# A change to a kernel

A Trainium2 kernel in raw Bass. Each change is traced through the code before it is run; then its result is given, and at the end why.

## The inputs

From the reference program:

~~~python
D_MODEL = 1024
BATCH = 1
SEQ = 256
DEPTH = 2
N_A = DEPTH // 2
N_B = DEPTH - N_A
CONV_W = 3
N_HEADS = 8
HEAD_DIM = D_MODEL // N_HEADS
BLOCK = 256
TOPK = 3
Q_CHUNK = 32
ROT_DIM = HEAD_DIM // 4
ROPE_THETA = 500000.0
MEM_LEN = 256
MEM_HEADS = 4
MEM_HEAD_DIM = D_MODEL // MEM_HEADS
D_FF = ((8 * D_MODEL + 3 * 256 - 1) // (3 * 256)) * 256
EPS = 1e-6
DEPTH_2 = 1
DN_HEADS = 8
DN_HEAD_DIM = 128
DN_WIDTH = DN_HEADS * DN_HEAD_DIM
CONV_K = 5
CHUNK = 64
MLA_HEADS = 8
Q_LORA = 512
KV_LORA = 256
NOPE_DIM = 128
ROPE_DIM = 64
V_DIM = 128
QK_DIM = NOPE_DIM + ROPE_DIM
MLA_WIDTH = MLA_HEADS * V_DIM
ROPE_THETA_2 = 10000.0
Q_BLOCK = 128
N_EXPERTS = 16
CAPACITY_FACTOR = 2
D_EXPERT = 1024
N_BRANCHES = 2
N_MOD = 6
IN_SPLITS = (3 * DN_WIDTH,
             DN_WIDTH,
             2 * DN_HEADS,
             2 * DN_HEADS,
             Q_LORA,
             KV_LORA,
             ROPE_DIM,
             N_BRANCHES * D_MODEL)
N_IN = sum(IN_SPLITS)
def setup_inputs(seed=0):
    out = dict(first_inputs(seed))
    for name, value in second_inputs(seed + 1).items():
        if name != "x":
            out[name + "_2"] = value
    return out
def setup_inputs(seed=0):
    import zlib
    import numpy as np
    out = dict(_drawn_inputs(seed))
    spreads = {}
    factors = {'norm_mem': 8.0,
     'norm_memkv': 8.0,
     'norm_ffn': 3.278,
     'norm_final': 2.714,
     'kv_norm': 8.0,
     'b_mod_2': 4.165,
     'g_mix_2': 5.612,
     'a_log_2': 2.745,
     'dn_o_gain_2': 8.0,
     'q_gain_2': 8.0,
     'w_uq_2': 3.131,
     'kv_gain_2': 8.0,
     'g_ffn_2': 5.005}
    for name, (base, spread) in spreads.items():
        noise = np.random.default_rng([zlib.crc32(name.encode()), seed]).standard_normal(out[name].shape)
        drawn = base * np.exp(spread * noise) if base else spread * noise
        out[name] = __import__('jax').numpy.asarray(drawn.astype(out[name].dtype))
    for name, factor in factors.items():
        out[name] = (out[name] * factor).astype(out[name].dtype)
    return out
~~~

## The kernel

This version passes the check below. Parts that the changes do not touch are left out, as marked.

~~~python
import math
import concourse.bass as bass
import numpy as np
from concourse import mybir
ALU = mybir.AluOpType
ACT = mybir.ActivationFunctionType
F32 = mybir.dt.float32
F32R = mybir.dt.float32r
I32 = mybir.dt.int32
AX_X = mybir.AxisListType.X
P = 128
EPS = 1e-6
RING = 4
# ... lines 14 to 16 left out
BANK = 512
SEQ = 256
D = 1024
KT = D // P
# ... lines 21 to 38 left out
class Queue:
    def __init__(self, sem, chain):
        self.sem, self.n, self.ops = sem, 0, []
        self.chain, self.links = chain, 0
    def do(self, fn, *after):
        self.n += 1
        def run(e):
            for sem, value in after:
                e.wait_ge(sem, value)
            fn(e).then_inc(self.sem, 1)
        self.ops.append(run)
        return (self.sem, self.n)
    def raw(self, fn):
        self.ops.append(fn)
class Chain:
    def __init__(self, e, sem, base):
        self.e, self.sem, self.base, self.k = e, sem, base, 0
    def link(self, ins):
        self.k += 1
        ins.then_inc(self.sem, 1)
        self.e.wait_ge(self.sem, self.base + self.k)
    def link_but_one(self, ins, last=False):
        self.k += 1
        ins.then_inc(self.sem, 1)
        if self.k > 1:
            self.e.wait_ge(self.sem, self.base + self.k - (0 if last else 1))
def build(nc, A, out):
    sbuf_at = {}
    top = [0]
    def place(name, shape, dt, offset=None):
        size = 4 * int(np.prod(shape[1:]))
        if offset is None:
            offset = top[0]
            top[0] += (size + 31) // 32 * 32
        sbuf_at[name] = offset
        return nc.alloc_sbuf_tensor_at(name, list(shape), dt, offset=BASE + offset)
    BASE = (nc.sbuf_base + 63) // 64 * 64
    S = {n: nc.alloc_semaphore(n) for n in (
# ... lines 77 to 79 left out
    raw_in = [nc.alloc_semaphore(f"raw_in{s}") for s in range(RING)]
# ... lines 81 to 86 left out
    G = bank[:4]
    X = bank[4:]
# ... lines 89 to 92 left out
    ident = place("ident", [P, P], F32)
# ... lines 94 to 108 left out
    F0 = top[0]
# ... lines 110 to 123 left out
    def finish(rows_done, rows):
        stored = nc.alloc_semaphore("stored")
# ... lines 126 to 155 left out
        (dst, src), = parts
# ... lines 157 to 161 left out
    def load_chunks(n, source, base, beside=None):
        def run(e):
            def one(c, u):
                slot = (base + u) % RING
                m = base + c
                e.wait_ge(S["chunk_used"], m + 1)
# ... lines 168 to 177 left out
    def hi_split(e, m, slot):
# ... lines 179 to 181 left out
        e.wait_ge(S["chunk_used"], m + 1)
        w = width_of(m)
        e.activation(whi[slot][:, 0:w], raw[slot][:, 0:w], ACT.Copy).then_inc(S["hi_ready"], 1)
    def lo_split(e, m, slot):
        e.wait_ge(S["hi_ready"], m + 1)
        e.wait_ge(S["chunk_used"], m + 1)
# ... lines 188 to 193 left out
    def gemm(n, source, pe_chunk, act_chunk=None, dve_chunk=None, ready=(), act_ready=(),
# ... lines 195 to 208 left out
        def run_pe(e):
            for sem, value in ready:
                if (sem, value) not in tiles_of:
                    e.wait_ge(sem, value)
            def one(c, u):
                slot = (base + u) % RING
                first = isinstance(c, int) and c == 0
# ... lines 216 to 223 left out
                pe_chunk(e, c, (u + b0) % RING, slot).then_inc(S["chunk_used"], 1)
# ... lines 225 to 233 left out
        def runner(split, chunk, waits, sem, evbase, links, chain):
            def run(e):
                def one(c, u):
                    splits(e, c, u, split)
                    if chunk is not None:
                        if isinstance(c, int) and c == 0:
                            for s_, v_ in waits:
                                e.wait_ge(s_, v_)
                        e.wait_ge(S["chunk_used"], RING + base + c + 1)
                        ch = Chain(e, chain[0], chain[1] + c * links)
                        chunk(e, c, (u + b0) % RING, ch).then_inc(sem, 1)
                        assert ch.k == links, (ch.k, links)
                if chunk is not None and n >= 2 * RING:
                    for s_, v_ in waits:
                        e.wait_ge(s_, v_)
# ... lines 249 to 261 left out
    def chunk_in_parts(source, parts, bk=None, act_chunk=None, dve_chunk=None, act_ready=(), dve_ready=(), dve_links=0, by_dve=False, split_at=0, beside=None, apart=False):
# ... lines 263 to 282 left out
        def run_last(e):
            parts[-1](e, bk, slot).then_inc(S["chunk_used"], 1)
        def run_act(e):
            for w in act_ready:
                e.wait_ge(*w)
            e.wait_ge(S["chunk_used"], RING + base + 1)
            act_chunk(e, 0, bk, None).then_inc(S["act_evac"], 1)
        def run_dve(e):
            for w in dve_ready:
                e.wait_ge(*w)
            e.wait_ge(S["chunk_used"], RING + base + 1)
# ... lines 294 to 297 left out
        for i, part in enumerate(parts[1:-1], 1):
# ... lines 299 to 323 left out
    def fm_chunk(bh, bl, width=256, kts=KT):
        fs = width // P
# ... lines 326 to 354 left out
    def fm_part(bh, bl, f, ks=range(KT), width=256):
        def part(e, u, slot):
# ... lines 357 to 363 left out
        return part
    def tm_part(bh, bl, t, ks=range(KT), width=256):
        def part(e, u, slot):
            xs = slice(t * P, (t + 1) * P)
# ... lines 368 to 374 left out
        return part
    def tm_pairs(bh, bl, pairs, width=256):
        def part(e, u, slot):
            for t, k in pairs:
                xs = slice(t * P, (t + 1) * P)
# ... lines 380 to 385 left out
        return part
# ... lines 387 to 389 left out
    def copy_tm(dst, width=256, first=0):
        return lambda e, c, u, ch: e.activation(
            dst[:, :, bass.ds(first + c * width, width)],
            G[u][:, 0:TT * width].rearrange("p (t n) -> p t n", t=TT), ACT.Copy)
    def add_tm(dst, width=256):
# ... lines 395 to 401 left out
    vat, r = {}, 0
    for n_, k_ in VROWS:
        vat[n_] = r
# ... lines 405 to 411 stand in the diff
    mix_in = nc.alloc_semaphore("first_gain_in")
    x_in = nc.alloc_semaphore("x_in")
    pos_in = nc.alloc_semaphore("positions_in")
    ang = place("ang", [P, 4, SEQ], F32, offset=sbuf_at["a_hi"] + 16384)
    pos_f = place("pos_f", [P, 2, SEQ], F32, offset=sbuf_at["a_hi"] + 20480)
    angles = place("angles", [P, 4, SEQ], F32, offset=sbuf_at["a_lo"] + 16384)
    pos_i = place("pos_i", [P, 2, SEQ], I32, offset=sbuf_at["a_lo"] + 20480)
# ... lines 419 to 422 left out
    def load_vectors(e):
        for n_, k_ in VROWS[1:]:
            src = A[n_]
            flat = src.rearrange(" ".join("abc"[:len(src.shape)]) + " -> (" + " ".join("abc"[:len(src.shape)]) + ")")
            e.dma_start(vrow[vat[n_]:vat[n_] + k_, 0, :], flat.rearrange("(k p) -> k p", p=P)).then_inc(misc, 16)
        w5 = A["conv_w_2"][0].rearrange("w (k p) -> (w k) p", p=P)
# ... lines 429 to 435 stand in the diff
    MISC = (misc, 16 * (len(VROWS) + 4))
    t_ones = pool.do(lambda e: e.memset(ones[:, :], 1.0))
    t_nh = pool.do(lambda e: e.memset(neg_half[:, :], -0.5))
    t = pool.do(lambda e: e.memset(eps[:, :], EPS))
    t_eps = pool.do(lambda e: e.memset(eps[:, 0:1], 128 * EPS), t)
    pool.do(lambda e: e.memset(ident[:, :], 0.0))
    t = pool.do(lambda e: e.memset(swap1[:, :], 0.0))
    t_id = pool.do(lambda e: e.affine_select(out=ident[:, :], in_=ident[:, :], compare_op=ALU.not_equal,
# ... lines 444 to 452 left out
    for n_ in range(4):
        dve.raw(lambda e, n_=n_: e.memset(small[:, 164 + n_:165 + n_], 0.0).then_inc(S["chunk_used"], 1))
    act.do(lambda e: e.activation(small[:, 160:161], neg_half[:, 0:1], ACT.Square), t_nh)
    for n_ in range(4):
        dve.raw(lambda e, n_=n_: e.memset(small[:, 179 + n_:180 + n_], 0.0).then_inc(S["act_evac"], 1))
        dve.raw(lambda e, n_=n_: e.memset(small[:, 168 + n_:169 + n_], 0.0).then_inc(S["dve_evac"], 1))
        dve.raw(lambda e, n_=n_: e.memset(small[:, 172 + n_:173 + n_], 0.0).then_inc(S["lo_ready"], 1))
    xfree = {0: None, 1: None, 2: None, 3: None}
# ... lines 461 to 463 left out
    def rstd_rows(src, ready, width, half=None, by_act=False):
# ... lines 465 to 467 left out
        a_ = dve.do(lambda e: e.tensor_tensor_reduce(
# ... lines 469 to 472 left out
        t = dve.do(lambda e: e.tensor_scalar(rs, ss, 1.0 / width, EPS, ALU.mult, ALU.add), a_, b_)
# ... lines 474 to 488 left out
    def turn_rows(src, ready, by_pair=None):
# ... lines 490 to 501 left out
    def split_features(toks, gain, free, into=None, behind=None):
# ... lines 503 to 631 left out
        tp = softmax(0, ts)
# ... lines 633 to 651 left out
        xfree[0] = xfree[1] = t_soft[heads - 1]
# ... lines 653 to 669 left out
    KEEP = F0 + 43072
    MW = D // 4
    cw = place("cw", [P, KT, 64], F32, offset=F0 + 41024)
    csil = place("csil", [P, KT], F32, offset=KEEP + 256)
    mrow = place("mrow", [P, MW], F32, offset=KEEP + 288)
    bcol = place("bcol", [P, 48], F32, offset=KEEP + 1312)
    bpair = place("bpair", [P, 16], F32, offset=KEEP + 1504)
    xgain, xbias = small[:, 140:148], small[:, 148:156]
    mod_used = nc.alloc_semaphore("mod_used")
    side_in = [nc.alloc_semaphore(f"mod_in{s}") for s in range(RING)]
# ... lines 680 to 682 left out
    def mod_load(v_, j):
        n_ = MOD_ORDER.index(v_)
        def load(e):
            if n_:
                e.wait_ge(mod_used, 4 * (n_ - 1) + j + 1)
            e.dma_start(side[j][:, :, :], A["w_mod_2"][0].rearrange("(k p) n -> p k n", p=P)
                        [:, 2 * j:2 * j + 2, v_ * D:(v_ + 1) * D]).then_inc(side_in[j], 16)
        return load
    def modulate(v_, j):
        n_ = MOD_ORDER.index(v_)
# ... lines 693 to 708 left out
                t = dve.do(lambda e: e.tensor_tensor(mrow[:, :], mrow[:, :], G[3][:, 0:MW], ALU.add), done, t_mod["row"])
# ... lines 710 to 712 left out
    mem_in = nc.alloc_semaphore("mem_in")
# ... lines 714 to 716 left out
    for t_ in range(TT):
# ... lines 718 to 721 left out
    def unread_identity(n):
        def run(e):
            e.wait_ge(*t_id)
            for _ in range(n):
                e.matmul(G[2][:, 0:P], ident[:, :], ident[:, :], start=True, stop=True)
        pe.raw(run)
    unread_identity(8)
    t = pe.do(lambda e: e.transpose(G[3][:, 0:16], vrow[0:16, 0, :], ident[0:16, 0:16]), (mix_in, 16), t_id)
# ... lines 730 to 738 left out
    for j in range(2):
        tp_ = pool.do(lambda e, j=j: e.tensor_copy(pos_f[:, j, :], pos_i[:, j, :]), (pos_in, 48))
        t = pool.do(lambda e, j=j: e.tensor_scalar(ang[:, 0, :], pos_f[:, j, :], invf[:, j:j + 1], None, ALU.mult), tp_, t)
        for q, shift in ((0, 0.25), (1, 0.0)):
# ... lines 743 to 745 left out
            for part, (a_, b_) in zip((TP1, TP2, TP3), ((0, 2), (2, 3), (3, 2))):
                t = pool.do(lambda e, p_=part, b_=b_: e.tensor_scalar(ang[:, b_, :], ang[:, 1, :], -p_, None, ALU.mult), t)
                t = pool.do(lambda e, a_=a_, b_=b_: e.tensor_tensor(ang[:, b_, :], ang[:, b_, :], ang[:, a_, :], ALU.add), t)
# ... lines 749 to 752 left out
    def copy_bc(first):
        return lambda e, c, u, ch: e.activation(bc_flat[:, (first + c) * BANK:(first + c + 1) * BANK], G[u][:, :], ACT.Copy)
    gemm(4, cols(W), fm_chunk(h_hi, h_lo), act_chunk=copy_bc(0), ready=[th])
    sp.raw(load_vectors)
    sp.raw(load_mem)
    V0 = X[0]
# ... lines 759 to 772 stand in the diff
    mem_rows = norm_rows(mem, [(mem_in, 16), th], by_act=True)
    gemm(4, cols(W, first=D), fm_chunk(h_hi, h_lo), act_chunk=copy_bc(4))
    t_bc = act_evacs()
    def conv_chunk(e, c, u, ch):
# ... lines 777 to 794 left out
    keys2 = [place("keys2a", [P, 6, SEQ], F32, offset=sbuf_at["a_lo"] + 16 * SEQ * 4),
             place("keys2b", [P, 2, SEQ], F32, offset=sbuf_at["a_hi"] + 16 * SEQ * 4)]
    t_memkv = split_features(turn_rows(xn, mem_rows), lambda k: col("norm_memkv", k), [t_vcol], into=h2)
    ev0 = st.evac_v
    gemm(4, cols(W, first=2 * D), fm_chunk(h_hi, h_lo), dve_chunk=conv_chunk, dve_links=9,
# ... lines 800 to 804 left out
    for j, (tab, n_) in enumerate(((rope1, ROT), (rope2, P))):
# ... lines 806 to 808 left out
    def mem_attention(l, features, into, key, vector):
# ... lines 810 to 812 left out
        if l == 0:
            gemm(2, cols(W, first=D), tm_chunk(*features), act_chunk=copy_tm(vv), act_ready=[x_ready])
        else:
            gemm(1, cols(W, first=D + 512), tm_chunk(*features), act_chunk=copy_tm(vv, first=512), act_ready=[x_ready],
# ... lines 817 to 828 left out
        to = attention(4, 2, 256 ** -0.5, score, vv, (pb0, pb1), ptb, [act_evacs(), dve_evacs()], free=[all_used()],
                       vector=vector)
# ... lines 831 to 871 left out
    down_bank = nc.alloc_semaphore("down_bank")
    down_n = {"n": 0}
    def down(n, source, beside, held):
# ... lines 875 to 878 left out
        def chunk(e, c, u, slot):
# ... lines 880 to 882 left out
            for kb in ([(kk, b) for b in DOWN_BANKS for kk in range(2)] if last else
                       [(kk, b) for kk in range(2) for b in DOWN_BANKS]):
                kk, b = kb
# ... lines 886 to 905 left out
    def gemm_straight(n, source, chunk, beside, held=0):
        base = st.n
        load_chunks(n, source, base, beside)
        def run_pe(e):
            for c in range(n):
                e.wait_ge(S["hi_ready"], base + c + 1)
                e.wait_ge(S["lo_ready"], RING + base + c + 1)
                chunk(e, c, c % RING, (base + c) % RING).then_inc(S["chunk_used"], 1)
# ... lines 914 to 921 left out
    def rope_fm(buf, tiles, tab, swap, rows, ready, tmp, first=0, between=None):
# ... lines 923 to 925 left out
        for j in range(n):
            kk = min(2, tiles - 2 * j)
# ... lines 928 to 987 left out
    to = attention(8, 1, 128 ** -0.5, score1, vv, (pb0, pb1), ptb, [t_q, t1, t_causal],
                   causal=causal, free=[all_used()], vector=0, beside={h: lambda: next(memory_side) for h in range(8)})
    gemm(4, cols(A["moba_w_o"][0]), tm_chunk(a_hi, a_lo), dve_chunk=add_tm(x), ready=[to])
    mem_attention(1, (h_hi, h_lo), h2, lambda k: keys2[k // 6][:, k % 6, :], 4)
    A0 = sbuf_at["a_hi"]
    XN = sbuf_at["xn"]
# ... lines 994 to 1002 left out
    gt_in, gfin_in = nc.alloc_semaphore("gt_in"), nc.alloc_semaphore("gfin_in")
    def load_late(e):
        for w in mem_done:
            e.wait_ge(*w)
        for j, v_ in enumerate((2, 5)):
            e.dma_start(gtb[:, j, :], A["b_mod_2"][:, v_ * D:(v_ + 1) * D].broadcast_to((P, D))).then_inc(gt_in, 16)
        e.dma_start(gfin[:, :], A["norm_final"].rearrange("(a d) -> a d", a=1).broadcast_to((P, D))).then_inc(gfin_in, 16)
        for j, nm in enumerate(("a_log_2", "dt_bias_2")):
            e.dma_start(dtb[:, j, :], A[nm].rearrange("a b c -> a (b c)").broadcast_to((P, 16))).then_inc(gfin_in, 16)
    def modulation_prepare():
        after = [all_used(), dve_evacs()]
        row = t_mod["row"]
        t0 = dve.do(lambda e: e.memset(mexp[:, :], 0.0), *after)
        for c in range(4):
            cs = slice(32 * c, 32 * c + 32)
            t1 = dve.do(lambda e, c=c, cs=cs: e.tensor_copy(mexp[cs, c * MW:(c + 1) * MW], mrow[cs, :]), t0, row)
        t = dve.do(lambda e: e.tensor_reduce(srow[:, :], ident[:, :].rearrange("p (c v) -> p v c", c=4), AX_X, ALU.add), t_id, *after)
        for j, v_ in enumerate((2, 5)):
            t2 = dve.do(lambda e, j=j, v_=v_: e.tensor_scalar(sel[:, j, :], ones[:, :], srow[:, v_:v_ + 1], None, ALU.mult), t)
        return row, t1, t2
    def modulation_rows(prepared):
# ... lines 1024 to 1032 stand in the diff
                mcol[:, j, :].rearrange("p (c h) -> p c h", h=2), src,
                bcol[:, 8 * v_:8 * v_ + 8].rearrange("p (c h) -> p c h", h=2), ALU.add), tp)
            if gain:
# ... lines 1036 to 1046 stand in the diff
            for hf in range(2):
                b = 1 + hf
                hs = slice(hf * BANK, (hf + 1) * BANK)
                tp = pe.do(lambda e, j=j, b=b, hs=hs: e.matmul(X[b][:, :], sel[:, j, :], mexp[:, hs], start=True, stop=True),
# ... lines 1051 to 1058 left out
    def gained(t_, hf, xs, tok):
        hs = slice(hf * BANK, (hf + 1) * BANK)
# ... lines 1061 to 1091 left out
    for hf in range(2):
# ... lines 1093 to 1100 left out
    for t_ in range(TT):
        t_x0 = dve.do(lambda e, t_=t_: e.tensor_scalar(x[:, t_, :], xn[:, t_, :], roots[:, t_:t_ + 1], None, ALU.mult), t_root1, th)
    Win = A["w_in_2"][0]
    S0 = sbuf_at["w_mod0"]
# ... lines 1105 to 1158 left out
    conv_silu = nc.alloc_semaphore("conv_silu")
# ... lines 1160 to 1214 left out
        return chunk_in_parts(cols(Win, first=C_Z + c * 256), [tm_part(h_hi, h_lo, t_, ks_) for t_ in range(TT) for ks_ in np.array_split(range(KT), pieces // 2)],
                              act_chunk=lambda e, c_, u, ch: e.activation(
                                  zs[:, :, c * 256:(c + 1) * 256], G[u][:, :].rearrange("p (t n) -> p t n", t=TT),
                                  ACT.Copy if c < 2 else ACT.Silu),
                              act_ready=[mod_done], bk=bk)
# ... lines 1220 to 1227 left out
        cs = slice(64 * b, 64 * b + 64)
        t_swap2 = half_swap(swap2[cs, cs], ROPE_2, t)
    gemm(3, cols(Win, first=C_CQ), fm_chunk(h_hi, h_lo), act_chunk=lat_evac, ready=[th], act_ready=[th, t_x0])
# ... lines 1231 to 1233 left out
        dst = slot[:, 0:KT * 96].rearrange("p (k n) -> p k n", k=KT)
# ... lines 1235 to 1251 left out
    for t_ in range(TT):
        tp = pe.do(lambda e, t_=t_: e.transpose(X[2][:, t_ * 96:t_ * 96 + 96], krab[:, t_ * P:(t_ + 1) * P], ident[0:96, 0:96]),
                   t_krab, xfree[2])
# ... lines 1255 to 1257 left out
    for j, (k0, k1) in enumerate(((0, 4), (4, 6))):
        tp = sums_done[j]
        t2 = dve.do(lambda e, j=j, n_=(k1 - k0) * P: e.tensor_scalar(rl[:, j, :], X[j][:, 0:SEQ], 1.0 / n_, EPS, ALU.mult, ALU.add), tp, th)
        xfree[j] = t2
        t3 = act.do(lambda e, j=j: e.activation(rl[:, j, :], rl[:, j, :], ACT.Sqrt), t2)
        t3 = dve.do(lambda e, j=j: e.reciprocal(rl[:, j, :], rl[:, j, :]), t3)
        for k in range(k0, k1):
            g_ = col("q_gain_2", k) if j == 0 else col("kv_gain_2", k - 4)
            t4 = dve.do(lambda e, j=j, k=k, g_=g_: e.scalar_tensor_tensor(
# ... lines 1267 to 1271 left out
    for t_ in range(TT):
        tp = pe.do(lambda e, t_=t_: e.transpose(X[3][:, t_ * P:(t_ + 1) * P], krT[:, t_, :, :].rearrange("p a n -> p (a n)"), ident[:, :]),
                   t_krT, xfree[3])
    t_krr = xfree[3] = act.do(lambda e: e.activation(krr[:, :], X[3][:, 0:SEQ], ACT.Copy), tp)
    conv[0].chunk(1)
    def uq_chunk(e, c, u, slot):
        e.wait_ge(*(xfree_at[c] if c < 2 else (S["act_evac"], ea_uq + c - 1)))
        w_hi, w_lo = (w[slot][:, 0:4 * 384].rearrange("p (k n) -> p k n", k=4) for w in (whi, wlo))
        pairs = [(G[u][:, hh * SEQ:(hh + 1) * SEQ], lambda w, k, hh=hh: w[:, k, 2 * P * hh:2 * P * hh + P]) for hh in range(2)]
        pairs.append((X[c % 2][:, 0:SEQ], lambda w, k: w[:, k, P:2 * P]))
        for dst, of in pairs:
# ... lines 1283 to 1292 left out
    rotated_in = [nc.alloc_semaphore(f"rotated_in{c}") for c in range(4)]
# ... lines 1294 to 1297 left out
        dst, v = uq_views(c, slot)
# ... lines 1299 to 1308 left out
    def ukv_chunk(e, c, u, slot):
        e.wait_ge(*(xfree_at[2 + c] if c < 2 else (S["act_evac"], ea_kv)))
        for hh in range(2):
            dst = G[u][:, hh * SEQ:(hh + 1) * SEQ]
            for k in range(2):
                a_ = k * BANK + hh * 256
# ... lines 1315 to 1318 left out
        for t_ in range(TT):
# ... lines 1320 to 1334 left out
        xfree[b] = t_ukv
# ... lines 1336 to 1339 left out
    tp = pe.do(lambda e: e.matmul(X[2][:, 0:SEQ], swap2[:, :], krr[:, :], start=True, stop=True), t_krr, t_swap2, xfree[2])
# ... lines 1341 to 1343 left out
        cs = slice(64 * b, 64 * b + 64)
        dve.do(lambda e, b=b, cs=cs: e.tensor_tensor(krz[b][cs, :], krr[cs, :], krt[cs, :], ALU.add), t, t_l)
# ... lines 1346 to 1360 left out
    for b in range(2):
        cs = slice(64 * b, 64 * b + 64)
        pool.do(lambda e, b=b, cs=cs: e.memset(blk[cs, cs], 1.0), t)
        pool.do(lambda e, b=b, cs=cs: e.memset(hal[cs, b, :], 1.0), t)
        t2 = pool.do(lambda e, b=b, cs=cs: e.memset(tri[cs, :, cs], 1.0), t)
        pool.do(lambda e, cs=cs: e.affine_select(out=id64[cs, :], in_=id64[cs, :], compare_op=ALU.not_equal,
                                                 fill=1.0, base=0, pattern=[[-1, CH]], channel_multiplier=1), t2)
        pool.do(lambda e, cs=cs: e.affine_select(out=tri[cs, 0, cs], in_=tri[cs, 0, cs], compare_op=ALU.is_ge,
                                                 fill=0.0, base=0, pattern=[[1, CH]], channel_multiplier=-1), t2)
        pool.do(lambda e, cs=cs: e.affine_select(out=tri[cs, 1, cs], in_=tri[cs, 1, cs], compare_op=ALU.is_ge,
                                                 fill=0.0, base=0, pattern=[[-1, CH]], channel_multiplier=1), t2)
# ... lines 1372 to 1376 left out
        for d_ in range(2):
            v_ = msk[cs, 0, d_, :].rearrange("p (n s) -> p n s", s=2)
# ... lines 1379 to 1382 left out
        for l in range(6):
            sz = 2 ** (l + 1)
            v_ = lev[cs, l, :].rearrange("p (n s) -> p n s", s=sz)
# ... lines 1386 to 1420 left out
        for t_ in range(TT):
# ... lines 1422 to 1770 left out
    def sig_tm(dst, func, first=0):
# ... lines 1772 to 1806 left out
    to = attention(8, 1, 192 ** -0.5, score2, vm, (pb0, pb1), ptb, [t_ukv, t_rope2, t_kz], free=[all_used()],
                   beside={"first": z_second, **{h: lambda h=h: beside_head(h) for h in range(1, 8)}},
                   behind={h: lambda h=h: behind_head(h) for h in (2, 4, 6, 7)})
# ... lines 1810 to 1812 left out
        gemm(1, cols(Win, first=col0 + c * 256), tm_chunk(h_hi, h_lo), act_chunk=sig_tm(dst, func, c * 256), act_ready=list(free))
# ... lines 1814 to 1884 left out
        for n_ in range(3):
# ... lines 1886 to 1904 left out
    def ga_part(c):
        pairs = [(t_, k) for t_ in range(TT) for k in range(KT)]
        return chunk_in_parts(cols(Win, first=C_G + c * 256), [tm_pairs(h_hi, h_lo, pairs[a_:b_]) for a_, b_ in ((0, 5), (5, 10), (10, 16))],
                              split_at=1 if c < 3 else None, act_chunk=lambda e, c_, u, ch: sig_tm(ga, ACT.Sigmoid, c * 256)(e, 0, u, ch), act_ready=group[0].done)
# ... lines 1909 to 1929 left out
    class OutNorm:
# ... lines 1931 to 1969 left out
        def features(self, j, bk, *free):
# ... lines 1971 to 1977 left out
            at = 8 * (1 - self.grp) + 2 * j
# ... lines 1979 to 2003 left out
        xfree[b] = xl[b][0]
# ... lines 2005 to 2010 left out
    def dn_part(e, dst, slot, ks, ts=range(TT)):
# ... lines 2012 to 2033 left out
    def unread_heads(n):
        b, waits = (dn_bank + 2) % RING, list(bank_free[(dn_bank + 2) % RING])
# ... lines 2036 to 2042 left out
        xfree[j] = onorm[1].features(j, X[j], xfree[j])
# ... lines 2044 to 2055 left out
        for kk in range(2):
# ... lines 2057 to 2063 left out
    def merged_features(c, t_in):
        tp = turn_columns(merged, c, X[c], t_in, xfree[c])
        x3 = X[c][:, :].rearrange("p (k t) -> p k t", k=2)
        dsl = slice(2 * c, 2 * c + 2)
        th = act.do(lambda e: e.activation(h_hi[:, dsl, :], x3, ACT.Copy), tp)
        tl = dve.do(lambda e: e.tensor_tensor(h_lo[:, dsl, :], x3, h_hi[:, dsl, :].bitcast(F32), ALU.subtract), th)
        xfree[c] = tl
# ... lines 2071 to 2074 left out
    rw_in = nc.alloc_semaphore("router_in")
    cE, m8, sm, iot = small[:, 64:80], small[0:N_EXP, 80:88], small[:, 88:96].rearrange("p (a t) -> p a t", a=4), small[:, 96:128]
    by_k = lambda v_: mcol[:, v_, :].rearrange("p (k a) -> p k a", a=1).broadcast_to((P, KT, N_EXP))
    zr = place("zr", [N_EXP, SEQ], F32, offset=sbuf_at["rope2"])
# ... lines 2079 to 2087 left out
        tp = pe.do(lambda e: e.matmul(X[3][:, 0:N_EXP], ones[:, :], aff[:, 0, 0, :], start=True, stop=True), t_b, xfree[3])
        xfree[3] = dve.do(lambda e: e.tensor_copy(cE, X[3][:, 0:N_EXP]), tp)
# ... lines 2090 to 2093 left out
    for c in range(1, 4):
        half = chunk_in_parts(cols(A["w_o_dn_2"][0], first=c * 256),
                              [lambda e, u, slot, c=c, t=t: dn_chunk(c, (t,))(e, 0, u, slot) for t in range(TT)],
                              dve_chunk=merge(c), dve_links=1, by_dve=True, split_at=0 if c < 3 else None)
        next(half)
# ... lines 2099 to 2102 left out
            t_cE = router_constant()
        for _ in half:
            pass
        t_merge[c] = dve_evacs()
# ... lines 2107 to 2119 stand in the diff
                yield "w_gate_2", x_, j
            for j in range(4):
                yield "w_up_2", x_, j
            if x_:
                for j in range(4):
# ... lines 2125 to 2134 stand in the diff
        e.dma_start(rw[:, :, :], A["w_router_2"][0].rearrange("(k p) n -> p k n", p=P)).then_inc(rw_in, 16)
        for n_ in range(3):
            load_expert(e, n_)
    sp.raw(early_experts)
    def next_experts(c):
        def run(e):
            if c == 2:
                e.wait_ge(*t_gated)
            for n_ in ((3, 4), (5,), (6,))[c]:
                load_expert(e, n_)
# ... lines 2145 to 2148 left out
    mk_ = place("mk_", [E, SEQ], F32, offset=sbuf_at["rope2"] + 1024)
    act.do(lambda e: e.activation(small[:, 177:178], neg_half[:, 0:1], ACT.Exp))
    def residual(c):
        def chunk(e, c_, u, ch):
            if c:
                e.wait_ge(S["dve_evac"], ev_r + c)
            cs = slice(c * 256, (c + 1) * 256)
# ... lines 2156 to 2162 left out
    def row_squares(c, t_in):
        for t_ in range(TT):
            cs = slice(c * 256, (c + 1) * 256)
# ... lines 2166 to 2174 left out
        tp = turn_columns(x, c, X[b], t_in, xfree[b])
# ... lines 2176 to 2192 left out
        for hf in range(2):
# ... lines 2194 to 2197 left out
        for t_ in range(TT):
# ... lines 2199 to 2203 left out
    def out_part(ks):
        def part(e, u, slot):
# ... lines 2206 to 2244 left out
    Sa = place("Sa", [P, TT, E * C], F32R, offset=sbuf_at["rope1"])
# ... lines 2246 to 2249 left out
    hx = [place(f"hx{j}", [P, KT * C], F32, offset=sbuf_at["h_lo"] + 6144 + 1024 * j) for j in range(2)]
    hT = [place(f"hT{j}", [P, 2, P], F32, offset=F0 + 41024 + 1024 * j) for j in range(2)]
# ... lines 2252 to 2264 left out
    for t_ in range(TT):
# ... lines 2266 to 2277 left out
    for t_ in range(TT):
        tp = pe.do(lambda e, t_=t_: e.transpose(X[1][0:E, t_ * P:(t_ + 1) * P], a0[:, t_, :], ident[:, :]), t_aff, xfree[1])
# ... lines 2280 to 2282 left out
    xfree[1] = t
    for r_ in range(C // 8):
        a_, b_ = r_ % 2, (r_ + 1) % 2
        t = dve.do(lambda e, a_=a_: e.max(m8, cur[:, a_, :]), t)
        t = dve.do(lambda e, a_=a_, b_=b_: e.match_replace(cur[:, b_, :], m8, cur[:, a_, :], -1.0), t)
    ps = cur[:, 1, :]
    t_mk = dve.do(lambda e: e.tensor_scalar(mk_[:, :], cur[:, 0, :], 0.0, None, ALU.is_lt), t)
    for t_ in range(TT):
        tp = pe.do(lambda e, t_=t_: e.transpose(X[1][:, t_ * E:(t_ + 1) * E], mk_[:, t_ * P:(t_ + 1) * P], ident[0:E, 0:E]),
# ... lines 2292 to 2294 left out
    for t_ in range(TT):
        tp = pe.do(lambda e, t_=t_: e.transpose(X[0][:, t_ * E:(t_ + 1) * E], ps[:, t_ * P:(t_ + 1) * P], ident[0:E, 0:E]), t, xfree[0])
# ... lines 2297 to 2299 left out
    H = E // 2
    half = lambda buf, t_, hf: buf[:, t_, hf * H * C:(hf + 1) * H * C].rearrange("p (e c) -> p e c", e=H)
    by_half = lambda v_, t_, hf: v_[:, t_, hf * H:(hf + 1) * H].rearrange("p (e a) -> p e a", a=1).broadcast_to((P, H, C))
    t_S = {}
    for hf in range(2):
        for t_ in range(TT):
            t_S[hf, t_] = dve.do(lambda e, t_=t_, hf=hf: e.tensor_tensor(
                half(Sa, t_, hf), iot.rearrange("p (a c) -> p a c", a=1).broadcast_to((P, H, C)),
                by_half(a1, t_, hf), ALU.is_equal), t, t_i)
    e_used, e_silu, e_hid, e_turned, e_hT, e_yev, e_gates, e_out = (nc.alloc_semaphore(n_) for n_ in (
        "expert_chunk_used", "expert_silu", "expert_hidden", "expert_turned", "expert_hidden_T",
        "expert_y_dve", "gates_turned", "expert_group_out"))
# ... lines 2312 to 2324 stand in the diff
    def first_gate(j, gathered):
        def run(e):
            e.wait_ge(*gathered)
            expert_chunk(e, "w_gate_2", 0, j, XG[0][:, 0:W4], lambda k: xeT[:, k, 0:C])
        pe.raw(run)
    for n_, (hf, k) in enumerate((hf, k) for hf in range(2) for k in range(KT)):
        b = 1 + n_ % 3
# ... lines 2332 to 2338 stand in the diff
        xfree[b] = xe_at[k]
        if n_ in (2, 4, 6, 8):
            first_gate(n_ // 2 - 1, xe_at[min(n_ - 1, KT - 1)])
    e4 = lambda buf, t_: buf[:, t_, :].rearrange("p (e c) -> p e c", e=E)
    for t_ in range(TT):
        t_SG = dve.do(lambda e, t_=t_: e.tensor_tensor(
# ... lines 2345 to 2369 stand in the diff
            if x_ >= 2:
                e.wait_ge(e_hid, x_ - 1)
            for name, o_ in (("w_gate_2", 0), ("w_up_2", W4)):
                for j in range(4):
                    if x_ == 0 and o_ == 0:
                        continue
                    expert_chunk(e, name, x_, j, XG[x_ % 2][:, o_:o_ + W4], lambda k: xeT[:, k, x_ * C:(x_ + 1) * C])
                    if x_ == E - 1:
                        unread(e, XG[E % 2], 4, Sa[:, 0, 0:384])
        def down(x_):
            e.wait_ge(e_hT, x_ + 1)
            if x_ == E - 1:
                into = XG[E % 2]
            elif x_:
                e.wait_ge(e_yev, x_)
                into = XD
            else:
# ... lines 2387 to 2393 stand in the diff
                    unread(e, XT, (2, 4, 2, 6)[j], Sa[:, 0, 0:384])
        def turn_hidden(x_):
            e.wait_ge(e_hid, x_ + 1)
            if x_:
                e.wait_ge(e_hT, x_)
# ... lines 2399 to 2405 stand in the diff
            e.wait_ge(*xe_at[KT - 1])
            for g_ in range(E // 4):
                for t_ in range(TT):
                    o_ = (g_ % 2) * SEQ + t_ * P
                    ins = e.transpose((XD, XT)[g_ // 2][:, o_:o_ + P], SG[:, t_, g_ * P:(g_ + 1) * P], ident[:, :])
# ... lines 2411 to 2417 left out
        for x_ in range(E):
# ... lines 2419 to 2424 left out
            if x_ == E - 1:
                unread(e, XG[E % 2], 4, Sa[:, 0, 0:384])
# ... lines 2427 to 2433 left out
    g2_in = nc.alloc_semaphore("g_final_in")
    def act_experts(e):
        for w in done_before:
            e.wait_ge(*w)
        def silu(x_):
# ... lines 2439 to 2441 left out
            e.activation(sg[x_ % 2][:, :], XG[x_ % 2][:, 0:W4], ACT.Silu).then_inc(e_silu, 1)
        def hidden_T(x_):
            e.wait_ge(e_turned, x_ + 1)
            if x_ >= 2:
                e.wait_ge(*used("w_down_2", x_ - 2, 3))
            e.activation(hT[x_ % 2][:, :, :], XT[:, 0:W4].rearrange("p (c q) -> p c q", c=2), ACT.Copy).then_inc(e_hT, 1)
# ... lines 2448 to 2458 left out
    def dve_experts(e):
        for w in done_before:
            e.wait_ge(*w)
        def hidden(x_):
# ... lines 2463 to 2465 left out
            e.tensor_tensor(hx[x_ % 2][:, :], sg[x_ % 2][:, :], XG[x_ % 2][:, W4:2 * W4], ALU.mult).then_inc(e_hid, 1)
        def y(x_):
            e.wait_ge(*used("w_down_2", x_, 3))
# ... lines 2469 to 2525 left out
~~~

## The check

Each version is built for the chip and then run in the instruction-level simulator with its race detector on. The run must end, and the outputs must be finite and agree with the reference within bounds. A version can fail by a data race, a semaphore race, a deadlock, NaN or inf, wrong values, a read of memory that it has not written, or a refusal by the build. The simulator fills memory that was never written with NaN and refuses most reads of bytes that still belong to an earlier tile.

## Change 1, to the kernel above

~~~diff
--- before.py
+++ after.py
@@ -405,7 +405,7 @@
         r += k_
     V1 = r
     vrow = place("vrow", [P, 3, P], F32, offset=F0 + 32832)
-    vpair = place("vpair", [12, 256], F32, offset=F0 + 34368)
+    vpair = place("vpair", [6, 512], F32, offset=F0 + 34368)
     def col(name, k=0):
         return vcol[:, vat[name] + k:vat[name] + k + 1]
     misc = nc.alloc_semaphore("vectors_in")
@@ -429,7 +429,7 @@
         e.dma_start(vrow[0:CONV2 * 24, 1, :], w5).then_inc(misc, 16)
         e.dma_start(vrow[0:48, 2, :], A["b_mod_2"].rearrange("a (k p) -> (a k) p", p=P)).then_inc(misc, 16)
         for j, v_ in enumerate((A["b_mod_2"][:, 3 * D:4 * D], A["b_mod_2"][:, 4 * D:5 * D], A["g_ffn_2"])):
-            e.dma_start(vpair[4 * j:4 * j + 4, :], v_.rearrange("a (c n) -> (a c) n", c=4)).then_inc(misc, 16)
+            e.dma_start(vpair[2 * j:2 * j + 2, :], v_.rearrange("a (c n) -> (a c) n", c=2)).then_inc(misc, 16)
         e.dma_start(invf[:, :], A["inv_freq"]).then_inc(pos_in, 16)
         for j, nm in enumerate(("positions", "positions_2")):
             e.dma_start(pos_i[:, j, :], A[nm].broadcast_to((P, SEQ))).then_inc(pos_in, 16)
@@ -759,14 +759,14 @@
     pe.do(lambda e: e.transpose(V0[:, 0:V1], vrow[0:V1, 0, :], ident[0:V1, 0:V1]), MISC, (mix_in, 16), t_id, xfree[0])
     pe.do(lambda e: e.transpose(V0[:, 128:128 + 120], vrow[0:120, 1, :], ident[0:120, 0:120]))
     pe.do(lambda e: e.transpose(V0[:, 248:296], vrow[0:48, 2, :], ident[0:48, 0:48]))
-    pairs = vpair[:, :].rearrange("r (p h) -> r h p", h=2)
-    for h in range(2):
-        t = pe.do(lambda e, h=h: e.transpose(V0[:, 296 + 12 * h:308 + 12 * h], pairs[:, h, :], ident[0:12, 0:12]))
+    fours = vpair[:, :].rearrange("r (p h) -> r h p", h=4)
+    for h in range(4):
+        t = pe.do(lambda e, h=h: e.transpose(V0[:, 296 + 6 * h:302 + 6 * h], fours[:, h, :], ident[0:6, 0:6]))
     dve.do(lambda e: e.tensor_copy(vcol[:, 16:V1], V0[:, 16:V1]), t)
     dve.do(lambda e: e.tensor_copy(bcol[:, :], V0[:, 248:296]))
-    by_pair = V0[:, 296:320].rearrange("p (h j c) -> p j c h", h=2, j=3)
+    by_four = V0[:, 296:320].rearrange("p (h j c) -> p j c h", h=4, j=3)
     for j, dst in enumerate((bpair[:, 0:8], bpair[:, 8:16], xgain)):
-        dve.do(lambda e, j=j, dst=dst: e.tensor_copy(dst.rearrange("p (c h) -> p c h", h=2), by_pair[:, j, :, :]))
+        dve.do(lambda e, j=j, dst=dst: e.tensor_copy(dst.rearrange("p (c h) -> p c h", h=4), by_four[:, j, :, :]))
     t_vcol = xfree[0] = dve.do(lambda e: e.tensor_copy(vcol[:, 128:248], V0[:, 128:248]))
     t = act.do(lambda e: e.activation(csil[:, :], vcol[:, vat["c_2"]:vat["c_2"] + KT], ACT.Silu), t_vcol)
     t_cw = dve.do(lambda e: e.tensor_copy(cw[:, :, 32:33], csil[:, :].rearrange("p (k a) -> p k a", a=1)), t, t_cw0)
@@ -1024,9 +1024,11 @@
         row, t1, t2 = prepared
         for h in range(2):
             tp = pe.do(lambda e, h=h: e.transpose(X[0][:, h * P:(h + 1) * P], mrow[:, h * P:(h + 1) * P], ident[:, :]), row, xfree[0])
-        for h in range(2):
-            tp = pe.do(lambda e, h=h: e.transpose(X[0][:, (2 + h) * P:(3 + h) * P], mrow[:, :].rearrange("p (q h) -> p h q", h=2)[:, h, :],
-                                                  ident[:, :]))
+        for h in range(4):
+            for a_ in range(2):
+                t4 = pe.do(lambda e, h=h, a_=a_: e.matmul(X[3][64 * a_:64 * a_ + 64, h * P:(h + 1) * P],
+                                                          mrow[:, :].rearrange("p (q h) -> p h q", h=4)[:, h, :], ident[:, :],
+                                                          start=True, stop=True), xfree[3])
         for j, (v_, gain) in enumerate(((0, None), (1, "g_mix_2"), (3, None), (4, "g_ffn_2"))):
             src = X[0][:, 0:2 * P].rearrange("p (h c v) -> p c h v", h=2, c=4)[:, :, :, v_]
             t = dve.do(lambda e, j=j, v_=v_, src=src: e.tensor_tensor(
@@ -1036,11 +1038,15 @@
                 t = dve.do(lambda e, j=j, gain=gain: e.scalar_tensor_tensor(
                     out=mcol[:, j, :], in0=mcol[:, j, :], scalar=1.0, in1=vcol[:, vat[gain]:vat[gain] + KT],
                     op0=ALU.add, op1=ALU.mult), t)
-        pv = X[0][:, 2 * P:4 * P].rearrange("p (h c v) -> p v c h", h=2, c=4)
-        ch2 = lambda v_: v_.rearrange("p (c h) -> p c h", h=2)
-        t = dve.do(lambda e: e.tensor_tensor(ch2(xbias), pv[:, 4, :, :], ch2(bpair[:, 8:16]), ALU.add), tp, t)
-        t = dve.do(lambda e: e.scalar_tensor_tensor(out=xgain, in0=xbias, scalar=1.0, in1=xgain, op0=ALU.add, op1=ALU.mult), t)
-        t = dve.do(lambda e: e.tensor_tensor(ch2(xbias), pv[:, 3, :, :], ch2(bpair[:, 0:8]), ALU.add), t)
+        for a_ in range(2):
+            fs = slice(64 * a_, 64 * a_ + 64)
+            pv = X[3][fs, :].rearrange("p (h c a v) -> p a v c h", h=4, c=2, a=2)[:, a_, :, :, :]
+            ch4 = lambda v_: v_[fs, :].rearrange("p (c h) -> p c h", h=4)
+            t = dve.do(lambda e, pv=pv, ch4=ch4: e.tensor_tensor(ch4(xbias), pv[:, 4, :, :], ch4(bpair[:, 8:16]), ALU.add), t4, t)
+            t = dve.do(lambda e, fs=fs: e.scalar_tensor_tensor(out=xgain[fs, :], in0=xbias[fs, :], scalar=1.0, in1=xgain[fs, :],
+                                                               op0=ALU.add, op1=ALU.mult), t)
+            t = dve.do(lambda e, pv=pv, ch4=ch4: e.tensor_tensor(ch4(xbias), pv[:, 3, :, :], ch4(bpair[:, 0:8]), ALU.add), t)
+        xfree[3] = t
         xfree[0] = t
         tcol = t
         for j in range(2):
@@ -2107,13 +2113,20 @@
     t_merged = t_merge[3]
     first_split(st.n + 1)
     E, C = N_EXP, CAP
-    NSLOT = 22
+    NSLOT, NCH = 22, 12 * E
     first = st.n + 4
     ring_at = [sbuf_at[f"{n_}{(first + i) % RING}"] for i in range(RING) for n_ in ("w_raw", "w_hi")]
-    wexp = [place(f"w_exp{i}", [P, 2, D], F32, offset=at)
-            for i, at in enumerate((F0 + 24576, F0 + 32768, A0 + 16384, A0 + 24576, A0 + 32768, S0, S0 + 24576,
-                                    S0 + 8192, S0 + 16384, A0, A0 + 8192, *ring_at, A0 + 40960, XN, sbuf_at["x"]))]
+    NP = NSLOT // 2
+    free_in_order = (F0 + 24576, F0 + 32768, A0 + 16384, A0 + 24576, A0 + 32768, S0, S0 + 24576,
+                     S0 + 8192, S0 + 16384, A0, A0 + 8192, *ring_at, A0 + 40960, XN, sbuf_at["x"])
+    pair_of = [next((i, j) for i in range(NSLOT) for j in range(NSLOT)
+                    if free_in_order[i] == a_ and free_in_order[j] == a_ + 8192)
+               for a_ in (F0 + 24576, A0 + 16384, S0, S0 + 16384, A0, *(min(free_in_order[i], free_in_order[i + 2]) for i in (11, 12, 15, 16)), A0 + 32768)] + [(20, 21)]
+    chunk_of = {i: 2 * m + hf for m, two in enumerate(pair_of) for hf, i in enumerate(two)}
+    wexp = {n_: place(f"w_exp{n_}", [P, 2, D], F32, offset=free_in_order[i]) for i, n_ in chunk_of.items()}
+    wpair = [place(f"w_pair{m}", [P, 4, D], F32, offset=free_in_order[two[0]]) for m, two in enumerate(pair_of[:-1])]
     e_in = [nc.alloc_semaphore(f"expert_in{s_}") for s_ in range(NSLOT)]
+    pair_in = [nc.alloc_semaphore(f"expert_pair_in{m}") for m in range(NP)]
     def order():
         for x_ in range(E):
             for j in range(4):
@@ -2125,10 +2138,29 @@
                     yield "w_down_2", x_ - 1, j
         for j in range(4):
             yield "w_down_2", E - 1, j
-    def load_expert(e, n_):
-        name, x_, j = list(order())[n_]
-        e.dma_start(wexp[n_ % NSLOT][:, :, :],
-                    A[name][0][x_][256 * j:256 * j + 256, :].rearrange("(p k) n -> p k n", k=2)).then_inc(e_in[n_ % NSLOT], 16)
+    def pair_rows(m):
+        name, x_, j = list(order())[2 * m]
+        return A[name][0][x_][256 * j:256 * j + 512, :].rearrange("(p k) n -> p k n", k=4)
+    def load_half(e, n_, sem):
+        e.dma_start(wexp[n_ % NSLOT][:, :, :], pair_rows(n_ // 2)[:, n_ % 2 * 2:n_ % 2 * 2 + 2, :]).then_inc(sem, 16)
+    def load_expert(e, i):
+        load_half(e, chunk_of[i], e_in[chunk_of[i]])
+    def load_pair(e, m):
+        if m == NCH // 2 - 1:
+            for hf in range(2):
+                load_half(e, 2 * m + hf, e_in[hf])
+        elif m % NP == NP - 1:
+            for hf in range(2):
+                load_half(e, 2 * m + hf, pair_in[m % NP])
+        else:
+            e.dma_start(wpair[m % NP][:, :, :], pair_rows(m)).then_inc(pair_in[m % NP], 16)
+    def landed(n_):
+        m = n_ // 2
+        if n_ < NSLOT:
+            return e_in[n_], 16
+        if m == NCH // 2 - 1:
+            return e_in[n_ % 2], 32
+        return pair_in[m % NP], (32 if m % NP == NP - 1 else 16) * (m // NP)
     def early_experts(e):
         for w in t_o:
             e.wait_ge(*w)
@@ -2312,13 +2344,15 @@
     XG, XD, XT = X[0:2], X[2], X[3]
     chunk_at = {key: n_ for n_, key in enumerate(order())}
     W4 = D // 4
+    def group_of(name, row, c):
+        return row[:, c * W4:(c + 1) * W4] if name == "w_down_2" else row.rearrange("p (q c) -> p c q", c=4)[:, c, :]
     def expert_chunk(e, name, x_, j, dst, lhs):
         n_ = chunk_at[name, x_, j]
-        e.wait_ge(e_in[n_ % NSLOT], 16 * (n_ // NSLOT + 1))
+        e.wait_ge(*landed(n_))
         for kk in range(2):
             for c in range(4):
                 ins = e.matmul(dst[32 * c:32 * c + 32, :], lhs(2 * j + kk),
-                               wexp[n_ % NSLOT][:, kk, c * W4:(c + 1) * W4],
+                               group_of(name, wexp[n_ % NSLOT][:, kk, :], c),
                                start=(j == 0 and kk == 0), stop=(j == 3 and kk == 1))
         ins.then_inc(e_used, 1)
     xe_at = {}
@@ -2332,7 +2366,7 @@
         cs = slice(hf * H * C, (hf + 1) * H * C)
         for i, (t_, part) in enumerate((t_, part) for t_ in range(TT) for part in (x_hi, x_lo)):
             tp = pe.do(lambda e, b=b, k=k, t_=t_, part=part, i=i, cs=cs: e.matmul(
-                X[b][:, 0:H * C], part[:, t_, (k // 2) * 256:(k // 2 + 1) * 256].rearrange("p (q h) -> p h q", h=2)[:, k % 2, :], Sa[:, t_, cs],
+                X[b][:, 0:H * C], part[:, t_, (k // 4) * 512:(k // 4 + 1) * 512].rearrange("p (q h) -> p h q", h=4)[:, k % 4, :], Sa[:, t_, cs],
                 start=(i == 0), stop=(i == 3)), t_S[hf, t_], t_rows[t_], xfree[b])
         xe_at[k] = act.do(lambda e, b=b, k=k, cs=cs: e.activation(xeT[:, k, cs], X[b][:, 0:H * C], ACT.Identity,
                                                                   bias=xbias[:, k:k + 1], scale=xgain[:, k:k + 1]), tp, *cap_free)
@@ -2345,25 +2379,25 @@
             e4(SG, t_), e4(Sa, t_).bitcast(F32), a0[:, t_, :].rearrange("p (e a) -> p e a", a=1).broadcast_to((P, E, C)), ALU.mult), tp)
     done_before = [(S["pe_done"], pe.n), (S["act_done"], act.n), (S["dve_done"], dve.n), act_evacs(), dve_evacs()]
     act.do(lambda e: e.activation(small[:, 178:179], neg_half[:, 0:1], ACT.Silu))
-    NCH = 12 * E
     def used(name, x_, j):
         return (e_used, chunk_at[name, x_, j] + 1)
     def sp_experts(e):
-        for n_ in range(7, NCH):
-            if n_ == 7:
+        for i in range(7, NSLOT):
+            if i == 7:
                 e.wait_ge(*t_merged)
-            elif 11 <= n_ < 19:
-                e.wait_ge(S["chunk_used"], RING + first - 4 + (n_ - 11) // 2 + 1)
-            elif n_ == 19:
+            elif 11 <= i < 19:
+                e.wait_ge(S["chunk_used"], RING + first - 4 + (i - 11) // 2 + 1)
+            elif i == 19:
                 e.wait_ge(*t_x1)
-            elif n_ == 20:
+            elif i == 20:
                 e.wait_ge(*t_rows[1])
-            elif n_ == 21:
+            elif i == 21:
                 e.wait_ge(*t_held)
                 e.wait_ge(*x_read[1])
-            elif n_ >= NSLOT:
-                e.wait_ge(e_used, n_ - NSLOT + 1)
-            load_expert(e, n_)
+            load_expert(e, i)
+        for m in range(NP, NCH // 2):
+            e.wait_ge(e_used, 2 * (m - NP) + 2)
+            load_pair(e, m)
     sp.raw(sp_experts)
     def pe_experts(e):
         def gate_up(x_):
@@ -2387,7 +2421,7 @@
                 e.wait_ge(e_gates, 2)
                 into = XD
             for j in range(4):
-                expert_chunk(e, "w_down_2", x_, j, into[:, 0:W4], lambda k: hT[x_ % 2][:, k % 2, (k // 2) * C:(k // 2 + 1) * C])
+                expert_chunk(e, "w_down_2", x_, j, into[:, 0:W4], lambda k: hT[x_ % 2][:, k // 4, (k % 4) * C:(k % 4 + 1) * C])
                 if x_ == E - 2:
                     unread(e, XG[E % 2], 4, Sa[:, 0, 0:384])
                 elif x_ == E - 1:
@@ -2399,7 +2433,7 @@
             else:
                 e.wait_ge(e_gates, 2)
             for c in range(2):
-                ins = e.transpose(XT[:, c * P:(c + 1) * P], hx[x_ % 2][:, :].rearrange("p (q h) -> p h q", h=2)[:, c, :], ident[:, :])
+                ins = e.transpose(XT[:, c * P:(c + 1) * P], hx[x_ % 2][:, c * P:(c + 1) * P], ident[:, :])
             ins.then_inc(e_turned, 1)
         def turn_gates():
             e.wait_ge(*t_SG)
~~~

### Trace

1. The hunks in order.
 - a) `vpair` goes from [12,256] to [6,512] at F0+34368, 1024 to 2048 bytes per partition.
 - b) `load_vectors` writes rows 2j..2j+2, `c=2`.
 - c) Four transposes of `fours` go into `V0[:, 296:320]`, and `by_four` feeds `bpair` and `xgain`.
 - d) `modulation_rows` replaces two X[0] transposes by eight matmuls into X[3], followed by DVE work on two partition halves, and sets `xfree[3]`.
 - e) `wexp` becomes a dict; `wpair`, `pair_in`, `load_half`, `load_pair` and `landed` are new.
 - f) `expert_chunk` waits on `landed(n_)` and uses `group_of`.
 - g) The gather lhs stride becomes 4.
 - h) `sp_experts` splits into first loads and pair loads.
 - i) The `hT` indexing in `down` and the `hx` slices in `turn_hidden` change.

2. vpair. It ends at F0+36416 instead of F0+35392. Apart from `wexp` and `wpair`, the buffers possibly placed there are in left-out lines, so nothing is claimed about them. DMA j writes rows 2j, 2j+1 (j=0: 0,1; j=2: 4,5), so all six rows are filled. `V0[:, 296+6h+r] = vpair[r, 4p+h]`; the last trip, h=3, covers 314:320. With "(h j c)", h=4, j=3, c is 2, so column 6h+2j+c matches row 2j+c. `dst[:, 4c+h]` holds feature 512c+4p+h. Consistent. The first copy waits on the last transpose's `t`, and the rest follow it on the DVE queue.

3. Matmuls into X[3]. MW=256, so "p (q h)" with h=4 gives q=64: the stationary operand is [128,64] and the output is 64 partitions by 128 columns, starting at partition 0 or 64. The Trainium skill's "TensorE: Matmul & The Clock Gate" allows column tiles to start at 0/32/64/96. Columns h*128 end at 512, exactly one bank. Each matmul uses `start=True` and none accumulates onto another, so clearing bits leaves the data intact. Could an unused mrow row holding NaN spread through the product with zeros? The line `tensor_tensor(mrow[:, :], mrow[:, :], G[3][:, 0:MW], ...)` covers all 128 rows, and mexp, copied from every mrow row, is already contracted in a matmul. No new exposure appears there.

4. Feature map of X[3]. `X[3][64a+q, 128h+pp] = mrow[pp, 4q+h]`, where pp = 32*c4+v is feature 256*c4+4q+h. Wanted is 512c+4(64a+q)+h, so c4 = 2c+a. The pattern "(h c a v) -> p a v c h" has v=32 and selects precisely that. The PSUM view is correct.

5. The DVE half loop. `Queue.do` builds `def run(e): ... fn(e).then_inc(...)` and does `self.ops.append(run)`. So `fn` is called later, not when `do` is called. What does each lambda bind? `pv=pv` is bound and was evaluated eagerly. `fs=fs` is bound in the scalar_tensor_tensor. `ch4=ch4` binds the function object, but its body is `lambda v_: v_[fs, :].rearrange(...)`, where `fs` is a free variable of `modulation_rows`. It is looked up when ch4 is called, inside the deferred lambda.

6. Running it: after the loop, `fs` is slice(64,128), and no printed line reassigns it. At emission:
 - a_=0, first op: out `xbias[64:128]`, in0 X[3] partitions 0:64, in1 `bpair[64:128]`. Both sides have 64 partitions, so shapes do not object. There is only one SBUF input, so the differing-quadrant rule for two SBUF inputs does not apply.
 - a_=0, second op: bound `fs` is slice(0,64): reads `xbias[0:64]` and `xgain[0:64]`, writes `xgain[0:64]`.
 - a_=0, third op: writes `xbias[64:128]` again.
 - a_=1: all three ops use 64:128 and give right values there.
 So `xbias[0:64]` is written by none of them.

7. Who else writes `xbias` = `small[:, 148:156]`? The printed writers of small touch 160, 164..175, 177..182, the `cE`, `m8`, `sm`, `iot` ranges up to 128, and `xgain` 140:148 from `by_four`. None covers 148:156. The removed code wrote all 128 partitions through `ch2(xbias)`. In the new version the read of `xbias[0:64]` by the second op therefore meets bytes that printed lines never write. An unseen earlier use of those columns would give wrong finite values instead.

8. Later effect: `bias=xbias[:, k:k + 1], scale=xgain[:, k:k + 1]` in the xeT activation covers all partitions, so half of every expert input would be spoiled in either case. The faulty scalar_tensor_tensor comes much earlier on DVE.

9. Ordering in the same place: the DVE op waits `t4, t`; PE took `row` on the earlier X[0] transposes of the same queue. The matmuls wait `xfree[3]`, whose last value is set in lines left out. After the loop `xfree[3] = t`, with t the last reader. No fault is printed.

10. Expert layouts. lhs k=2j+kk needs row 512*(k//4)+4p+k%4. `pair_rows` with "(p k)", k=4 puts k=0,1 in the even chunk and 2,3 in the odd one; the gather slice `(k // 4) * 512`, h=4 agrees. Gate/up group c takes columns 4q+c, so `hx[32c+t, q]` is hidden 4q+c. Transposing slice c' yields hidden 512c'+4p+c at `hT[p, c', 32c+t]`, which `hT[:, k // 4, (k % 4) * C...]` reads. Correct.

11. Slots and counts. NSLOT=22, NP=11, NCH=192, 96 pairs. pair_of has 5+4+1+1 = 11 entries. m=11 waits e_used>=2, and chunk 22's `landed` is pair_in[0]>=16. m=21 (slot 10, two halves) gives 32. The middle m=54 has 54//11=4, 54%11=10: 128 = four pairs of halves. The last, m=95, uses e_in[0] and e_in[1], each already 16 from chunks 0 and 1, then 32. Each reuse waits for both chunks to be consumed. Whether the ring addresses pair up by 8192 depends on `first` and on placements left out; four ring slots pair as 0-1 and 2-3 only if `first` is even.

12. Weighing. Layout algebra and semaphore counts hold. The late-bound `fs` inside `ch4` is certain on every schedule: lower-half xbias is never filled, and the next DVE op reads it. The forecast is a failure by a read of never-written memory; NaN is the same event seen at the value, and wrong finite values would need an unseen earlier write of those columns.

Verdict before the run: it reads memory that it has not written, or goes out of bounds (chance of passing: 4 in 100).

### Result

The version read memory that it had not written, or went out of bounds.

~~~text
RuntimeError: Attempt to read data for sbuf tensor small_68 (id: 25) accessed memory that's uninitialized
~~~

## Why change 1 failed

Another version passed the same check. Against the failing version:

~~~diff
--- before.py
+++ after.py
@@ -1041,7 +1041,7 @@
         for a_ in range(2):
             fs = slice(64 * a_, 64 * a_ + 64)
             pv = X[3][fs, :].rearrange("p (h c a v) -> p a v c h", h=4, c=2, a=2)[:, a_, :, :, :]
-            ch4 = lambda v_: v_[fs, :].rearrange("p (c h) -> p c h", h=4)
+            ch4 = lambda v_, fs=fs: v_[fs, :].rearrange("p (c h) -> p c h", h=4)
             t = dve.do(lambda e, pv=pv, ch4=ch4: e.tensor_tensor(ch4(xbias), pv[:, 4, :, :], ch4(bpair[:, 8:16]), ALU.add), t4, t)
             t = dve.do(lambda e, fs=fs: e.scalar_tensor_tensor(out=xgain[fs, :], in0=xbias[fs, :], scalar=1.0, in1=xgain[fs, :],
                                                                op0=ALU.add, op1=ALU.mult), t)
@@ -2123,8 +2123,9 @@
                     if free_in_order[i] == a_ and free_in_order[j] == a_ + 8192)
                for a_ in (F0 + 24576, A0 + 16384, S0, S0 + 16384, A0, *(min(free_in_order[i], free_in_order[i + 2]) for i in (11, 12, 15, 16)), A0 + 32768)] + [(20, 21)]
     chunk_of = {i: 2 * m + hf for m, two in enumerate(pair_of) for hf, i in enumerate(two)}
-    wexp = {n_: place(f"w_exp{n_}", [P, 2, D], F32, offset=free_in_order[i]) for i, n_ in chunk_of.items()}
-    wpair = [place(f"w_pair{m}", [P, 4, D], F32, offset=free_in_order[two[0]]) for m, two in enumerate(pair_of[:-1])]
+    wpair = [place(f"w_exp_pair{m}", [P, 4, D], F32, offset=free_in_order[two[0]]) for m, two in enumerate(pair_of[:-1])]
+    wexp = [wpair[m][:, 2 * hf:2 * hf + 2, :] for m in range(NP - 1) for hf in range(2)]
+    wexp += [place(f"w_exp{i}", [P, 2, D], F32, offset=free_in_order[i]) for i in pair_of[-1]]
     e_in = [nc.alloc_semaphore(f"expert_in{s_}") for s_ in range(NSLOT)]
     pair_in = [nc.alloc_semaphore(f"expert_pair_in{m}") for m in range(NP)]
     def order():
~~~

In `modulation_rows`, `ch4 = lambda v_: v_[fs, :].rearrange(...)` binds `fs` late. `Queue.do` only appends `run`, so the operations are emitted after the loop, when `fs` is `slice(64, 128)`.

For `a_=0` the bound `pv` reads X[3] partitions 0:64, but `ch4(xbias)` writes `xbias[64:128]`. The next operation binds `fs=fs` correctly and reads `xbias[0:64]`, which is `small[0:64, 148:156]`. No printed line writes those bytes. The message names only tensor `small_68`, so this `scalar_tensor_tensor` is the likely reader. The deciding rules are Python closure binding, from the code, and the checker's refusal of unwritten bytes, from the message.

The repair `lambda v_, fs=fs:` fixes the slice for each pass, so `xbias[0:64]` is written before it is read. That is a cure and does not merely silence the check. The replaced code wrote `ch2(xbias)` over all 128 partitions.

A chip would be harmed too: `xgain[0:64]` is multiplied by one plus whatever `small` held, and `xbias[0:64]` then serves as the `bias` of the `xeT` activations. This was not run on a chip.

The trace in hindsight. Steps 5 to 7 decided it: deferred emission, the late `fs`, and no printed writer of `small[0:64, 148:156]`. Recounted: 11 pairs of slots, 192 chunks, counts of 32 at m=21 and 128 at m=54.

The result settles step 7's doubt that an earlier unseen write might give finite values instead. Steps 2, 9 and 11 leaned on left-out lines (neighbours of `vpair`, the last `xfree[3]`, the parity of `first`). The passing version keeps all three.

Steps 10 and 11 did not ask who writes the refilled bytes: `wpair` is the DMA target, while `expert_chunk` reads the separately placed `wexp`. The passing version makes `wexp` views of `wpair` for the first ten pairs of slots; the last pair has no `wpair` and is still placed by itself. Whether the separate names alone would fail was not run.

To carry over. When a change slices by partition inside a loop that builds deferred lambdas, check every free variable of every helper they call, not just the lambda's own defaults. Then list which partitions each operation writes at emission.
